# A change to a kernel

A Trainium2 kernel in Tile. Each change is traced through the code before it is run; then its result is given, and at the end why.

## The inputs

From the reference program:

~~~python
D_MODEL = 1024
BATCH = 1
SEQ = 256
DEPTH = 2
CONV_CH = D_MODEL // 2
CONV_WIDTH = 31
DIFF_QK_DIM = 64
DIFF_V_DIM = 2 * DIFF_QK_DIM
DIFF_HEADS = D_MODEL // 256
MOBA_HEAD_DIM = 64
MOBA_HEADS = D_MODEL // 128
MOBA_BLOCK = 256
MOBA_TOPK = 3
MOBA_Q_CHUNK = 32
ATTN_Q_BLOCK = 128
D_FF = 4 * D_MODEL
ROPE_THETA = 10000.0
N_BRANCHES = 3
LN_EPS = 1e-5
NEG = -1e30
DEEPNORM_ALPHA = (2.0 * DEPTH) ** 0.25
DEEPNORM_BETA = (8.0 * DEPTH) ** -0.25
COLS_CONV = 2 * CONV_CH
COLS_DIFF_QK = 2 * DIFF_HEADS * DIFF_QK_DIM
COLS_DIFF_V = DIFF_HEADS * DIFF_V_DIM
COLS_MOBA = MOBA_HEADS * MOBA_HEAD_DIM
COLS_GATE = N_BRANCHES * D_MODEL
IN_COLS = COLS_CONV + 2 * COLS_DIFF_QK + COLS_DIFF_V + 3 * COLS_MOBA + COLS_GATE
DEPTH_2 = 1
N_HEADS = 8
HEAD_DIM = 64
ATTN_WIDTH = N_HEADS * HEAD_DIM
KV_RANK = 128
IDX_HEADS = 8
IDX_DIM = 64
TOPK_MAX = 256
Q_BLOCK = 128
CHUNK = 128
GMLP_GROUPS = 4
GMLP_GROUP_DIM = 128
GMLP_WIDTH = GMLP_GROUPS * GMLP_GROUP_DIM
NUM_BUCKETS = 32
def setup_inputs(seed=0):
    out = dict(first_inputs(seed))
    for name, value in second_inputs(seed + 1).items():
        if name != "x":
            out[name + "_2"] = value
    return out
def setup_inputs(seed=0):
    import zlib
    import numpy as np
    out = dict(_drawn_inputs(seed))
    spreads = {}
    factors = {'b_gate': 5.037,
     'conv_b': 4.14,
     'conv_ln_g': 10.295,
     'conv_ln_b': 4.185,
     'lam_q1': 5.681,
     'lam_k1': 2.8,
     'lam_q2': 3.899,
     'lam_k2': 5.542,
     'diff_subln_g': 4.717,
     'b_ff1': 3.237,
     'kv_norm_g_2': 64.0,
     'ln_v_g_2': 162.52,
     'ln_v_b_2': 63.808,
     'b_spatial_2': 143.972,
     'norm1_g_2': 3.248,
     'norm2_g_2': 16.386,
     'router_group_b_2': 20.917,
     'router_expert_b_2': 50.815,
     'final_norm_g_2': 200.0,
     'rel_bias_2': 5.256}
    for name, (base, spread) in spreads.items():
        noise = np.random.default_rng([zlib.crc32(name.encode()), seed]).standard_normal(out[name].shape)
        drawn = base * np.exp(spread * noise) if base else spread * noise
        out[name] = __import__('jax').numpy.asarray(drawn.astype(out[name].dtype))
    for name, factor in factors.items():
        out[name] = (out[name] * factor).astype(out[name].dtype)
    return out
~~~

## The kernel

This version passes the check below. Parts that the changes do not touch are left out, as marked.

~~~python
import math
from contextlib import ExitStack
import numpy as np
import concourse.bass as bass
import concourse.tile as tile
from concourse import mybir
from concourse._compat import with_exitstack
F32 = mybir.dt.float32
F32R = mybir.dt.float32r
BF16 = mybir.dt.bfloat16
I32 = mybir.dt.int32
U32 = mybir.dt.uint32
AF = mybir.ActivationFunctionType
OP = mybir.AluOpType
AX = mybir.AxisListType.X
PSUM = bass.MemoryType.PSUM
T = 256
D = 1024
DEPTH = 2
NEG = -1e30
ALPHA = (2.0 * DEPTH) ** 0.25
CAP = 64
NE = 32
def _tm(w):
    k, n = w.shape
    kk = 2048 // n
    return [w[i * kk * 128:(i + 1) * kk * 128].reshape(kk, 128, n).transpose(1, 0, 2).reshape(128, 2048)
            for i in range(k // (128 * kk))]
def _fm(w):
    k, n = w.shape
    nk = k // 128
# ... lines 32 to 100 left out
def _colpack(p, second):
    parts, off = [], 0
    def put(name, a):
        nonlocal off
        full = np.zeros((128, a.shape[1]), np.float32)
# ... lines 106 to 130 left out
def _rowpack(p):
# ... lines 132 to 150 left out
    put("rb", np.concatenate([p["router_group_b_2"][0], np.full(4, -3e38, np.float32), p["router_expert_b_2"][0]]))
# ... lines 152 to 157 left out
def _constpack():
    parts, off = [], 0
    def put(name, a):
        nonlocal off
        full = np.zeros((128, a.shape[1]), np.float32)
        full[:a.shape[0]] = a
        parts.append(full)
# ... lines 165 to 182 left out
def _pack(inputs):
# ... lines 184 to 186 left out
    return {
# ... lines 188 to 194 left out
        "xt": x.reshape(2, 128, D).transpose(1, 0, 2).reshape(128, 2048),
# ... lines 196 to 198 left out
def net_kernel(ctx: ExitStack, tc: tile.TileContext, ws, wgu, wdn, cols, cols2, rows, cons, xt, xf, out, dbg=None):
    nc = tc.nc
    V, S, G, PE, SP = nc.vector, nc.scalar, nc.gpsimd, nc.tensor, nc.sync
    dbg = dbg or (lambda name, ap: None)
    cp = ctx.enter_context(tc.tile_pool(name="cp", bufs=1))
    wrp = ctx.enter_context(tc.tile_pool(name="wrp", bufs=3))
    sp = ctx.enter_context(tc.tile_pool(name="sp", bufs=2))
    wsp = ctx.enter_context(tc.tile_pool(name="wsp", bufs=6))
    up = ctx.enter_context(tc.tile_pool(name="up", bufs=16))
    pp = ctx.enter_context(tc.tile_pool(name="pp", bufs=2, space=PSUM))
    def U(name, dt=F32):
        return up.tile([128, 1024], dt, tag="u", name=name)
    def B(name, tag, dt=F32):
        return pp.tile([128, 512], dt, tag="tm" if tag == "tm" else "w", name=name, bufs=4)
    def sm(name, n, dt=F32, bufs=None):
        size, nb = next(c for c in ((96, 16), (384, 8), (512, 6)) if n <= c[0])
        t = sp.tile([128, size], dt, tag=f"s{size}", name=name, bufs=nb)
        return t[:, :n]
# ... lines 217 to 228 left out
    G.memset(wt, 0.0)
    oneb = cp.tile([128, 128], BF16, name="oneb")
    V.memset(oneb, 1.0)
    def warm(n):
        ps = B("warm", "w")
        for _ in range(n):
            PE.matmul(ps[:, 0:128], oneb, oneb, start=True, stop=True)
    warm(48)
# ... lines 237 to 247 left out
    ident = con("id", 128)
# ... lines 249 to 253 left out
    def row(name, tile_ap=None):
        o, n = _ROWS[name]
        t = U("row") if tile_ap is None else tile_ap
        SP.dma_start(t[:, :n], bass.AP(tensor=rows.tensor, offset=rows.offset + o, ap=[[0, 128], [1, n]]))
        return t[:, :n]
    def rstd(var, eps, n, scale=None):
        a = sm("rs_a", 16)
        if scale is None:
            V.tensor_scalar(a[:, :n], var, eps, None, op0=OP.add)
        else:
            V.tensor_scalar(a[:, :n], var, scale, eps, op0=OP.mult, op1=OP.add)
        r = sm("rs_r", 16, bufs=4)
        G.tensor_tensor(r[:, :n], a[:, :n], expo[:, :n], op=OP.pow)
        return r[:, :n]
    def rstd_rows(ss, eps):
        r = sm("rs_r", 16)
        G.tensor_tensor(r[:, 1:2], ss, epsd[:, 0:1] if eps == 1e-5 else epsd[:, 1:2], op=OP.add)
        G.tensor_tensor(r[:, 0:1], r[:, 1:2], expo[:, 0:1], op=OP.pow)
        return r[:, 0:1]
    def row32(name):
        r = row(name)
        S.activation(r, r, AF.Copy, scale=32.0)
# ... lines 276 to 278 left out
    ND = len(sources)
    qmap = [(u, r) for u in range(ND) for r in range(sources[u][1])]
    raws, quarts, last_low = {}, {}, []
    LA = 2
    NU0, NU1 = 5, 4
    def load(u):
        if u < ND and u not in raws:
            n = sources[u][1]
            t = wrp.tile([128, 4096], F32, tag="raw", name="raw")
            if u > 1:
                SP.dma_start(t[:, :n * 1024], sources[u][0])
            else:
                for r in range(n):
                    if u == 0 and r % 2 == 0:
                        SP.dma_start(X0[r // 2], xf[:, r * 512:(r + 2) * 512])
                    SP.dma_start(t[:, r * 1024:(r + 1) * 1024], sources[u][0][:, r * 1024:(r + 1) * 1024])
            if u == 1:
                SP.dma_start(ct, cons[:, :192])
                SP.dma_start(ct2, cons[:, 192:CW])
                SP.dma_start(pt, cols)
            raws[u] = t
# ... lines 300 to 307 stand in the diff
        raw = raws[u][:, r * 1024:(r + 1) * 1024]
# ... lines 309 to 328 stand in the diff
        xsrc += [wdn[p][:, r * 1024:(r + 1) * 1024] for r in range(4)]
    ring = ["u"] * NU0 + ["b"] * NB + ["r"] * 12 + ["wh", "wl"] * 6 + ["u"] * NU1
    xq = []
    def ahead_x(n):
        while len(xq) < min(n, len(xsrc)):
            i = len(xq)
            j = i % len(ring)
            if ring[j] == "r":
                j -= NU0 + NB
                if j % 4 == 0:
                    state["raw"] = wrp.tile([128, 4096], F32, tag="raw", name="rawx")
                t = state["raw"][:, (j % 4) * 1024:(j % 4 + 1) * 1024]
# ... lines 341 to 347 left out
            xq.append(t)
    def split2(h, l, src, scale=None):
        if scale is None:
            S.activation(h, src, AF.Copy)
            V.tensor_tensor(l, src, h.bitcast(F32), op=OP.subtract)
        else:
            S.activation(h, src, AF.Copy, scale=scale)
            V.scalar_tensor_tensor(l, src, scale, h.bitcast(F32), op0=OP.mult, op1=OP.subtract)
    class FM:
        def __init__(self, n, name):
            self.H = [U(name + "h", F32R) for _ in range(n)]
            self.L = [U(name + "l", F32R) for _ in range(n)]
        def h(self, k):
            return self.H[k // 4][:, (k % 4) * 256:(k % 4 + 1) * 256]
        def l(self, k):
            return self.L[k // 4][:, (k % 4) * 256:(k % 4 + 1) * 256]
    def mm3(o, lh, ll, rh, rl, first, last):
        PE.matmul(o, lh, rh, start=first, stop=False)
        PE.matmul(o, lh, rl, start=False, stop=False)
        PE.matmul(o, ll, rh, start=False, stop=last)
    def dense_fm(x, nt, nk, done, side=None):
        per = 1024 // (nk * 128)
        bank = None
        for q in range(nt // per):
            wh, wl = quarter()
            for j in range(per):
                n = q * per + j
                if n % 2 == 0:
                    bank = B("fm", "fm")
                o = bank[:, (n % 2) * 256:(n % 2 + 1) * 256]
                for k in range(nk):
                    c = (j * nk + k) * 128
                    mm3(o, wh[:, c:c + 128], wl[:, c:c + 128], x.h(k), x.l(k), k == 0, k == nk - 1)
                if n % 2 == 1 or n == nt - 1:
# ... lines 382 to 409 stand in the diff
                if side and k in (3, 5):
                    side()
            done(banks[0], 0)
# ... lines 413 to 437 stand in the diff
                q2.append(quarter())
                for t in range(2):
# ... lines 440 to 447 stand in the diff
            if k < nk - hold:
                for t in range(2):
                    tm_tile(x, banks[t], t, k0 + k, w[0], w[1], first and k == 0, False)
            else:
                qs.append((k, w))
                tm_tile(x, banks[0], 0, k0 + k, w[0], w[1], first and k == 0, k == nk - 1)
        if done:
            done(0)
# ... lines 456 to 496 stand in the diff
        q = [qr[64 * j:64 * j + 64, c] for j in range(2)]
        k = [kr[64 * j:64 * j + 64, c] for j in range(2)]
        mask = mneg3 if sel is None else sel
        for t, kc, masked in ((0, slice(0, 128), True), (1, slice(0, 256), True)) if sel is not None else (
                (0, slice(0, 128), True), (1, slice(0, 128), False), (1, slice(128, 256), True)):
            o = slice(t * 128 + kc.start, t * 128 + kc.stop)
            for j in range(2):
                PE.matmul(ps[j][:, o], q[j][:, t * 128:(t + 1) * 128], k[j][:, kc], start=True, stop=not masked)
            for j in range(2):
# ... lines 506 to 508 left out
    def softmax(src, sums):
        nm = sm("nm", 2, bufs=4)
        V.tensor_reduce(nm[:, 0:1], src[:, 0:128], AX, OP.max, negate=True)
        V.tensor_reduce(nm[:, 1:2], src[:, 128:384], AX, OP.max, negate=True)
        p = sm("pexp", 384, bufs=4)
        S.activation(p[:, 0:128], src[:, 0:128], AF.Exp, bias=nm[:, 0:1], accum_out=sums[:, 0:1])
        S.activation(p[:, 128:384], src[:, 128:384], AF.Exp, bias=nm[:, 1:2], accum_out=sums[:, 1:2])
        return p
    def probs_t(a):
        ps = B("pt", "at")
        PE.transpose(ps[:, 0:128], a[:, 0:128], ident)
        PE.transpose(ps[:, 128:256], a[:, 128:256], ident)
        PE.transpose(ps[:, 256:384], a[:, 256:384], ident)
        at = sm("aT", 384)
        S.activation(at, ps[:, 0:384], AF.Copy)
        return at
    def pv_fm(o, at, v, i):
        v = [[v[:, t * 512 + (2 * i + j) * 64:t * 512 + (2 * i + j + 1) * 64] for t in range(2)] for j in range(2)]
        for oc, t, ac in ((slice(0, 128), 0, slice(0, 128)), (slice(128, 256), 0, slice(128, 256)),
                          (slice(128, 256), 1, slice(256, 384))):
            for j in range(2):
                PE.matmul(o[64 * j:64 * j + 64, oc], v[j][t], at[j][:, ac],
                          start=t == 0, stop=oc.start == 0 or t == 1)
    cosn, sinn = con("cos", 256), con("sin", 256)
    def rope_done(dst, scale):
        rr = {}
        def f(bank, i):
# ... lines 536 to 546 left out
            G.tensor_tensor(r[:, 0:256], t1[:, 0:256], t2[:, 256:512], op=OP.subtract)
            G.tensor_tensor(r[:, 256:512], t1[:, 256:512], t2[:, 0:256], op=OP.add)
# ... lines 549 to 558 left out
    def step(jobs):
        if jobs:
            try:
                next(jobs[0])
            except StopIteration:
                jobs.pop(0)
    def pump_attn(n=1):
        for _ in range(n):
            step(attn_jobs)
    def pump(n=1):
        for _ in range(n):
# ... lines 570 to 572 left out
    RATES = dict(dq=(0, 2), dk=(3, 0), mq=(0, 4), mk=(2, 2), g1=(2, 4), yb=(2, 4), g2=(2, 4),
                 yc=(0, 4), g0=(2, 4), qi=(4, 0), q=(5, 0), u=(5, 0), gb=(4, 0), pb=(4, 0), ga=(4, 0))
    due = [0, 0]
    def pace(name):
        def f():
            for i, jobs in enumerate((side_jobs, attn_jobs)):
# ... lines 579 to 583 left out
    def two(*jobs):
        jobs = list(jobs)
        while jobs:
            for j in list(jobs):
                try:
                    next(j)
                except StopIteration:
                    jobs.remove(j)
                yield
# ... lines 593 to 599 left out
    tabd = tc.dram_tile([8, 128, 256], F32, name="tabd")
    def prepare():
        V.tensor_copy(identb, ident)
# ... lines 603 to 606 left out
        G.memset(expo, -0.5)
        G.memset(epsd[:, 0:1], 1e-5 * D)
        G.memset(epsd[:, 1:2], 1e-6 * D)
# ... lines 610 to 614 left out
        for l in range(DEPTH):
            lr = sm("lamr", 256)
            row(f"lam{l}", lr)
# ... lines 618 to 625 left out
            V.tensor_tensor(lam[:, l:l + 1], le[:, 0:1], le[:, 1:2], op=OP.subtract)
            V.tensor_scalar(sgc[:, l:l + 1], col(f"sg{l}"), 1.0 - li, None, op0=OP.mult)
        G.memset(hpad[:, :, 0:30], 0.0)
    arena, used = cp.tile([128, 704], F32, name="arena"), [0]
    vec = arena[:, 0:384]
    def biases():
        buck = sm("buck", 384)
        SP.dma_start(buck, cons[:, CW:])
        psb = B("vec", "at")
        PE.matmul(psb[0:8, 0:384], col("rel", 0, 8)[0:32], buck[0:32], start=True, stop=True)
        V.tensor_copy(vec[0:8], psb[0:8, 0:384])
    def bands():
        for part, m0 in enumerate((255, 127)):
            o = vec[0:8, 0:384]
            src = bass.AP(tensor=o.tensor, offset=o.offset + m0, ap=[o.ap[0], [-1, 128], [1, 128]])
            SP.dma_start(tabd[:, :, part * 128:(part + 1) * 128], src)
    R = [None, None]
    X = FM(2, "x")
    ahead(1)
    for h in range(2):
        V.tensor_copy(X.H[h], X0[h])
        V.tensor_tensor(X.L[h], X0[h], X.H[h].bitcast(F32), op=OP.subtract)
        split(2 * h)
        split(2 * h + 1)
    late = None
    for l in range(DEPTH):
# ... lines 652 to 658 left out
        dense_v(x, take_v(vd), late=late, n2=512, done2=take_v(vm))
# ... lines 660 to 666 left out
        def diff_job(part, l=l, dq=dq, dk=dk, vd=vd, yb=yb, obd=obd):
            for h in range(part, 4, 2):
                ps = scores(dq, dk, h)
                yield
                sums = sm("dsum", 4)
# ... lines 672 to 677 left out
                for t, c in ((0, slice(0, 128)), (1, slice(128, 384))):
                    S.activation(p[1][:, c], p[1][:, c], AF.Copy, scale=rc[:, 2 + t:3 + t])
                    V.scalar_tensor_tensor(a[:, c], p[0][:, c], rc[:, t:t + 1], p[1][:, c],
                                           op0=OP.mult, op1=OP.subtract)
                yield
                at = probs_t(a)
                yield
                if h % 2 == 0:
                    obd[h // 2] = B("dpv", "at")
# ... lines 687 to 690 left out
                PE.matmul(o[:, 0:128], at[:, 0:128], v0, start=True, stop=True)
                PE.matmul(o[:, 128:256], at[:, 128:256], v0, start=True, stop=False)
                PE.matmul(o[:, 128:256], at[:, 256:384], v1, start=False, stop=True)
                yield
                if h % 2 == 0:
                    continue
                c2 = slice((h // 2) * 512, (h // 2 + 1) * 512)
                osb, on, ss = sm("osb", 512), sm("on", 512), sm("oss", 4)
                S.activation(osb, ob, AF.Copy)
                for a in range(4):
                    c = slice(a * 128, (a + 1) * 128)
                    S.activation(on[:, c], osb[:, c], AF.Square, accum_out=ss[:, a:a + 1])
                r = rstd(ss, 1e-5, 4, scale=1.0 / 128)
                yield
                for a in range(4):
                    c = slice(a * 128, (a + 1) * 128)
                    S.activation(on[:, c], osb[:, c], AF.Copy, scale=r[:, a:a + 1])
                yield
                ps = B("ot", "at")
                for a in range(4):
                    PE.transpose(ps[:, a * 128:(a + 1) * 128], on[:, a * 128:(a + 1) * 128], ident)
                split2(yb.H[0][:, c2], yb.L[0][:, c2], ps, scale=sgc[:, l:l + 1])
                yield
        asb = U("asb")
        def take_a(bank, i):
            S.activation(asb[:, i * 512:(i + 1) * 512], bank, AF.Copy, scale=0.5)
# ... lines 717 to 724 left out
        def conv_job(l=l, ya=ya):
            acc = U("cacc")
            for c in range(4):
                o = acc[:, c * 256:(c + 1) * 256]
                V.tensor_scalar(o, hpad[:, c, 0:256], col(f"cw{l}", c * 31), col(f"cb{l}", c), op0=OP.mult, op1=OP.add)
                for j in range(1, 31):
                    V.scalar_tensor_tensor(o, hpad[:, c, j:j + 256], col(f"cw{l}", c * 31 + j), o,
                                           op0=OP.mult, op1=OP.add)
                    if j % 4 == 0:
                        yield
            cn = U("cn")
            for t in range(2):
                ps = B("ct", "at")
                for c in range(4):
                    PE.transpose(ps[:, c * 128:(c + 1) * 128],
                                 acc[:, c * 256 + t * 128:c * 256 + (t + 1) * 128], ident)
# ... lines 741 to 745 left out
                V.tensor_scalar(cn[:, t * 512:(t + 1) * 512], ps, mv[:, 0:1], r, op0=OP.subtract, op1=OP.mult)
                yield
            for hp in range(2):
                ps = B("cb", "at")
                for c2 in range(2):
                    for t in range(2):
                        c = hp * 2 + c2
                        PE.transpose(ps[:, c2 * 256 + t * 128:c2 * 256 + (t + 1) * 128],
                                     cn[:, t * 512 + c * 128:t * 512 + (c + 1) * 128], ident)
                th = sm("cth", 512)
                z = sm("cz", 512)
                for c2 in range(2):
                    c = hp * 2 + c2
                    s = slice(c2 * 256, (c2 + 1) * 256)
# ... lines 760 to 763 left out
                s = slice(hp * 512, (hp + 1) * 512)
                split2(ya.H[0][:, s], ya.L[0][:, s], z)
                yield
        side_jobs.append(conv_job())
        dense_fm(x, 4, 8, rope_done(dq, 0.125), pace("dq"))
        dense_fm(x, 4, 8, rope_done(dk, 1.0), pace("dk"))
        attn_jobs.append(two(diff_job(0), diff_job(1)))
# ... lines 771 to 774 left out
        def moba_job(part, mq=mq, mk=mk, vm=vm, yc=yc, obm=obm):
            for i in range(part, 4, 2):
                ps = scores(mq, mk, i)
                yield
                p = []
                for j in range(2):
                    sums, rc = sm("msum", 2), sm("mrec", 2)
                    p.append(softmax(ps[j], sums))
                    V.reciprocal(rc, sums)
                    for t, c in ((0, slice(0, 128)), (1, slice(128, 384))):
                        S.activation(p[j][:, c], p[j][:, c], AF.Copy, scale=rc[:, t:t + 1])
                    yield
                at = []
                for j in range(2):
                    at.append(probs_t(p[j]))
                    yield
                if i % 2 == 0:
                    obm[i // 2] = B("mpv", "at")
                ob = obm[i // 2]
                pv_fm(ob[:, (i % 2) * 256:(i % 2 + 1) * 256], at, vm, i)
                if i % 2 == 1:
                    s = slice((i // 2) * 512, (i // 2 + 1) * 512)
                    split2(yc.H[0][:, s], yc.L[0][:, s], ob)
                yield
        attn_jobs.append(two(moba_job(0), moba_job(1)))
        m = [U("m"), U("m")]
        M = None
        for bi, (br, y) in enumerate(((1, yb), (2, yc), (0, ya))):
            gt = [U("gt"), U("gt")]
            def take_gate(bank, i, gt=gt, br=br):
                for a in range(2):
                    n = 2 * i + a
                    S.activation(gt[n // 4][:, (n % 4) * 256:(n % 4 + 1) * 256], bank[:, a * 256:(a + 1) * 256],
                                 AF.Tanh, scale=0.5, bias=bgh[:, l * 24 + br * 8 + n:l * 24 + br * 8 + n + 1])
            dense_fm(x, 8, 8, take_gate, pace(("g1", "g2", "g0")[bi]))
# ... lines 810 to 812 left out
            else:
                drain()
                M = FM(2, "M")
            def take_y(bank, i, gt=gt, bi=bi):
# ... lines 817 to 823 left out
                if bi == 2:
                    s = slice((i % 2) * 512, (i % 2 + 1) * 512)
                    split2(M.H[i // 2][:, s], M.L[i // 2][:, s], d, scale=0.5)
            dense_fm(y, 8, 4, take_y, pace(("yb", "yc", "yc")[bi]))
        banks = [[B("acc", "tm") for _ in range(2)] for _ in range(2)]
        if l == 0:
            R = [U("r"), U("r")]
            for t in range(2):
                SP.dma_start(R[t], xt[:, t * 1024:(t + 1) * 1024])
# ... lines 833 to 853 stand in the diff
        for i in range(9):
            if i < 8:
                nh = FM(1, "hid")
                def take_h(bank, j, nh=nh, i=i):
                    r = sm("hr", 512)
                    for a in range(2):
                        n = i * 4 + 2 * j + a
                        S.activation(r[:, a * 256:(a + 1) * 256], bank[:, a * 256:(a + 1) * 256], AF.Relu,
                                     bias=col(f"bf1{l}", n))
                    V.tensor_tensor(r, r, r, op=OP.mult)
                    s = slice(j * 512, (j + 1) * 512)
                    split2(nh.H[0][:, s], nh.L[0][:, s], r)
                if i == 0:
                    pre = U("pre")
                    def take_pre(bank, t, pre=pre):
                        S.activation(pre[:, t * 512:(t + 1) * 512], bank, AF.Copy)
                    dense_v(X, take_pre, tags="w", late=late)
                    for j in range(2):
                        bank = B("pt", "w")
                        for a in range(2):
                            for t in range(2):
                                c = t * 512 + (2 * j + a) * 128
                                PE.transpose(bank[:, a * 256 + t * 128:a * 256 + (t + 1) * 128], pre[:, c:c + 128], ident)
                        take_h(bank, j)
                else:
                    dense_fm(X, 4, 8, take_h)
# ... lines 880 to 883 left out
            if i and i < 8:
                dense_rows(hid, banks, 0, 4, i == 1)
            if i < 8:
                hid = nh
        last = l == DEPTH - 1
        if last:
            par2.extend([U("p2a"), U("p2b")])
            SP.dma_start(par2[0], cols2[:, 0:1024])
            SP.dma_start(par2[1][:, :cols2.shape[1] - 1024], cols2[:, 1024:])
# ... lines 893 to 920 stand in the diff
        S.activation(b, src, AF.Copy)
        S.activation(a, src, AF.Square)
        V.tensor_scalar(a, a, 0.044715, 1.0, op0=OP.mult, op1=OP.add)
# ... lines 924 to 930 stand in the diff
    def norm_v(t):
        v = sm("gv", 512)
        gelu2(v, vn[:, t * 512:(t + 1) * 512], 512)
        st = sm("cst", 6)
        V.bn_stats(st, v)
        mv = sm("cmv", 2)
        V.bn_aggr(mv, st)
        r = rstd(mv[:, 1:2], 1e-6, 1, scale=0.25)
        rh = sm("rh", 1)
        V.tensor_scalar(rh, r, 0.5, None, op0=OP.mult)
        V.tensor_scalar(v, v, mv[:, 0:1], rh, op0=OP.subtract, op1=OP.mult)
        G.tensor_tensor(v, v, lvg, op=OP.mult)
        G.tensor_tensor(vn[:, t * 512:(t + 1) * 512], v, lvb, op=OP.add)
    ckt = U("ckt")
    cks, kit, kif, cTT = (ckt[:, i * 256:(i + 1) * 256] for i in range(4))
    witm = cp.tile([128, 16], F32, name="witm")
    Kh, v2 = U("Kh"), U("v2")
    ckss = sm("ckss", 2)
    def take_ck(bank, t):
        c = slice(t * 128, (t + 1) * 128)
        S.activation(cks[:, c], bank[:, 0:128], AF.Copy)
        S.activation(sm("cksq", 128), bank[:, 0:128], AF.Square, accum_out=ckss[:, t:t + 1])
        V.tensor_copy(kit[:, c].rearrange("p (a d) -> p a d", a=2),
# ... lines 954 to 959 stand in the diff
            c = slice(t * 128, (t + 1) * 128)
            S.activation(cks[:, c], cks[:, c], AF.Copy, scale=r[:, t:t + 1])
        yield
        yield
        ps = B("ck", "at")
        for t in range(2):
            c = slice(t * 128, (t + 1) * 128)
            PE.transpose(ps[:, t * 128:(t + 1) * 128], cks[:, c], ident)
            PE.transpose(ps[:, 256 + t * 128:256 + (t + 1) * 128], kit[:, c], ident)
        S.activation(cTT, ps[:, 0:256], AF.Copy, scale=col("kvg"))
        S.activation(kif, ps[:, 256:512], AF.Copy)
        yield
        yield
        for hp in range(2):
            ps = B("kh", "at")
            for a in range(2):
                PE.matmul(ps[:, a * 256:(a + 1) * 256], col("wuk", (hp * 2 + a) * 128, 128), cTT, start=True, stop=True)
            S.activation(Kh[:, hp * 512:(hp + 1) * 512], ps, AF.Copy)
            yield
        for t in range(2):
            ps = B("v2", "at")
            PE.matmul(ps, cTT[:, t * 128:(t + 1) * 128], col("wuv", 0, 512), start=True, stop=True)
            S.activation(v2[:, t * 512:(t + 1) * 512], ps, AF.Copy)
            yield
        G.tensor_tensor(wsm[:, 0:512].rearrange("p (g i) -> p g i", g=4),
                        col("wsp", 0, 512).rearrange("p (g i) -> p g i", g=4),
                        con("tril", 128)[:, None, :].to_broadcast([128, 4, 128]), op=OP.mult)
        for t in range(2):
            norm_v(t)
            yield
    side_jobs.append(ckv_job())
    qif, qf = U("qif"), U("qf")
    selm = Y(192).bitcast(BF16)
    def take_to(dst, scale=1.0):
        def f(bank, i):
            S.activation(dst[:, i * 512:(i + 1) * 512], bank, AF.Copy, scale=scale)
        return f
    dense_fm(x, 4, 8, take_to(qif), pace("qi"))
    def index_job():
        acc = U("iacc")[:, :384]
        for i in range(4):
            ps = [B("ix", "tm"), B("ix", "tm")]
# ... lines 1002 to 1007 left out
            for j in range(2):
# ... lines 1009 to 1011 left out
                for t, cc in ((0, slice(0, 128)), (1, slice(128, 384))):
# ... lines 1013 to 1017 left out
                yield
        V.tensor_tensor(acc[:, 0:128], acc[:, 0:128], con("mneg", 128), op=OP.add)
        V.tensor_tensor(acc[:, 256:384], acc[:, 256:384], con("mneg", 128), op=OP.add)
        for r in range(8):
            for cc in (slice(0, 128), slice(128, 384)):
# ... lines 1023 to 1025 left out
            yield
        V.tensor_scalar(acc, acc, -2e38, NEG, op0=OP.is_gt, op1=OP.mult)
        V.tensor_tensor(selm, acc, mneg3, op=OP.add)
        yield
    side_jobs.append(index_job())
# ... lines 1031 to 1036 left out
    def gmlp_job():
        for gp in range(2):
            ps = B("sp", "at")
            for a in range(2):
                g = gp * 2 + a
                for t in range(2):
                    PE.matmul(ps[:, a * 256 + t * 128:a * 256 + (t + 1) * 128],
                              vn[:, t * 512 + g * 128:t * 512 + (g + 1) * 128], wsm[:, g * 128:(g + 1) * 128],
                              start=True, stop=True)
            v = sm("gv", 512)
            V.tensor_tensor(v.rearrange("p (g t i) -> p g t i", g=2, t=2), ps.rearrange("p (g t i) -> p g t i", g=2, t=2),
                            bsr[:, gp * 256:(gp + 1) * 256].rearrange("p (g i) -> p g i", g=2)[:, :, None, :]
                            .to_broadcast([128, 2, 2, 128]), op=OP.add)
            s = slice(gp * 512, (gp + 1) * 512)
            V.tensor_tensor(v, v, uf[:, s], op=OP.mult)
            split2(yb2.H[0][:, s], yb2.L[0][:, s], v, scale=0.5)
            yield
    ob2 = {}
    def attn2_job(part0):
        for i in range(part0, 4, 2):
            ps = scores(qf, Kh, i, selm)
            s = [sm("s2", 384), sm("s2", 384)]
            for j in range(2):
                for part in range(3):
                    cc = slice(part * 128, (part + 1) * 128)
                    V.tensor_tensor(s[j][:, cc], ps[j][:, cc], bandv[part][:, 2 * i + j, :], op=OP.add)
            yield
            p = []
            for j in range(2):
                sums, rc = sm("msum", 2), sm("mrec", 2)
                p.append(softmax(s[j], sums))
                V.reciprocal(rc, sums)
                for t, cc in ((0, slice(0, 128)), (1, slice(128, 384))):
                    S.activation(p[j][:, cc], p[j][:, cc], AF.Copy, scale=rc[:, t:t + 1])
                yield
            at = []
            for j in range(2):
                at.append(probs_t(p[j]))
                yield
            if i % 2 == 0:
                ob2[i // 2] = B("mpv", "at")
            ob = ob2[i // 2]
            pv_fm(ob[:, (i % 2) * 256:(i % 2 + 1) * 256], at, v2, i)
            if i % 2 == 1:
                sl = slice((i // 2) * 512, (i // 2 + 1) * 512)
                split2(ya2.H[0][:, sl], ya2.L[0][:, sl], ob)
            yield
    side_jobs.insert(0, gmlp_job())
    side_jobs.append(two(attn2_job(0), attn2_job(1)))
    m = [U("m"), U("m")]
    for bi, y in enumerate((yb2, ya2)):
# ... lines 1088 to 1091 left out
        if bi == 1:
            drain()
            M = FM(2, "M")
            ahead_x(NU0 + NB)
        def take_y2(bank, i, gt=gt, bi=bi):
# ... lines 1097 to 1100 left out
            else:
                V.scalar_tensor_tensor(g, g, 1.0, bank, op0=OP.add, op1=OP.mult)
                V.tensor_tensor(d, d, g, op=OP.add)
                s = slice((i % 2) * 512, (i % 2 + 1) * 512)
                split2(M.H[i // 2][:, s], M.L[i // 2][:, s], d, scale=0.5)
        dense_fm(y, 8, 4, take_y2, pace("pb") if bi == 0 else None)
    banks = [[B("acc", "tm") for _ in range(2)] for _ in range(2)]
    n2r = row32("n2g")
    hF = [U("hF"), U("hF")]
    hm = [[sm("hm", 512) for _ in range(2)] for _ in range(2)]
    yb4 = [[None, None], [None, None]]
    psl, psn = B("lg", "at"), B("pos", "at")
    rbr = row("rb", sm("rbr", 40))
# ... lines 1114 to 1128 left out
    def route(t):
# ... lines 1130 to 1138 left out
        o2 = tiny("o2", 32)
        V.tensor_scalar(o2, con("iota", 32), ex[:, 1:2], None, op0=OP.is_equal)
        V.scalar_tensor_tensor(selb[:, t], con("iota", 32), ex[:, 0:1], o2, op0=OP.is_equal, op1=OP.add)
        PE.matmul(psn[:, t * 32:(t + 1) * 32], trib, selb[:, t], start=True, stop=t == 0)
        if t:
            PE.matmul(psn[:, 32:64], oneb, selb[:, 0], start=False, stop=True)
            PE.matmul(psn[:, 64:96], oneb, selb[:, 0], start=True, stop=False)
            PE.matmul(psn[:, 64:96], oneb, selb[:, 1], start=False, stop=True)
        V.scalar_tensor_tensor(posm[:, t], psn[:, t * 32:(t + 1) * 32], 1.0, selb[:, t], op0=OP.add, op1=OP.mult)
        parts[t] = (lg, gm, me, em)
    def rms2(t):
# ... lines 1150 to 1156 stand in the diff
            c = slice(h * 512, (h + 1) * 512)
            V.scalar_tensor_tensor(hm[t][h], r2[:, c], rs, n2r[:, c], op0=OP.mult, op1=OP.mult)
# ... lines 1159 to 1165 stand in the diff
                      start=k == 0, stop=k == 7)
        route(t)
        one_hot(sr0, 0, t)
    def one_hot(sr, g, t):
        V.tensor_tensor(sr[:, t * 256:(t + 1) * 256].rearrange("p (e s) -> p e s", e=4),
                        con("iota", 64)[:, None, :].to_broadcast([128, 4, 64]),
                        posm[:, t, g * 4:(g + 1) * 4][:, :, None].to_broadcast([128, 4, 64]), op=OP.is_equal)
    sr0 = sm("sr", 512, F32R)
    dense_rows(M, banks, 0, 8, True, rms2)
    cov = cp.tile([128, 64], F32, name="cov").rearrange("p (t c) -> p t c", t=2)
    cmi = cp.tile([128, 1], I32, name="cmi")
    cparts = cp.tile([128, 2, 3, 32], BF16, name="cparts")
    def weights():
        for t in range(2):
            lg, gm, me, em = parts[t]
            nm, gs, e, ge = tiny("nm", 2), tiny("gs", 2), tiny("e", 32), tiny("ge", 4)
            V.tensor_scalar(nm[:, 0:1], gm[:, 0:1], -1.0, None, op0=OP.mult)
            V.tensor_scalar(nm[:, 1:2], em[:, 0:1], -1.0, None, op0=OP.mult)
            S.activation(ge, lg[:, 0:4], AF.Exp, bias=nm[:, 0:1], accum_out=gs[:, 0:1])
            S.activation(e, me, AF.Exp, bias=nm[:, 1:2])
            V.scalar_tensor_tensor(e, e, 1.0, selb[:, t], op0=OP.mult, op1=OP.mult, accum_out=gs[:, 1:2])
# ... lines 1187 to 1190 left out
        V.scalar_tensor_tensor(cov, pos, float(CAP), comb, op0=OP.is_ge, op1=OP.mult)
        V.tensor_reduce(nm[:, 0:1], psn[:, 64:96], AX, OP.max)
        V.tensor_copy(cmi, nm[:, 0:1])
        ch = two_tiles("ch")
        V.tensor_scalar(ch, comb, 0.5, None, op0=OP.mult)
        for i in range(3):
            V.tensor_copy(cparts[:, :, i, :], ch)
            if i < 2:
                V.tensor_tensor(ch, ch, cparts[:, :, i, :], op=OP.subtract)
    hH = [U("hH", F32R), U("hH", F32R)]
    hL = [U("hL", F32R), U("hL", F32R)]
    for t in range(2):
        for h in range(2):
            s = slice(h * 512, (h + 1) * 512)
            split2(hH[t][:, s], hL[t][:, s], hm[t][h])
    def gather(g):
# ... lines 1207 to 1214 left out
        G.tensor_copy(sb, sr.bitcast(F32))
        xg = XG
        for k2 in range(4):
            ps = B("ga", "at")
            for kk in range(2):
                c = slice((k2 * 2 + kk) * 128, (k2 * 2 + kk + 1) * 128)
                o = ps[:, kk * 256:(kk + 1) * 256]
# ... lines 1222 to 1227 left out
            else:
                S.activation(dst, ps, AF.Copy)
            yield
        pc = B("cs", "at")
# ... lines 1232 to 1240 left out
        pst = B("pst", "at", BF16)
# ... lines 1242 to 1246 left out
        S.activation(st, pst, AF.Copy)
# ... lines 1248 to 1251 left out
    def gate_up(p):
        xg, cs, st = G_[p // 2]
        p2 = p % 2
        ps = B("gu", "fm")
# ... lines 1256 to 1270 left out
    def turn(p):
        th = HF[p]
        ps = B("ht", "at")
        for c in range(2):
            PE.transpose(ps[:, c * 128:(c + 1) * 128], th[:, c * 128:(c + 1) * 128], ident)
        hf = sm("hf", 256)
        S.activation(hf, ps[:, 0:256], AF.Copy)
        HF[p] = hf
    def down(p):
        hf, st = HF.pop(p), G_[p // 2][2]
        o2 = []
        for half in range(2):
            ps = B("dn", "fm")
# ... lines 1284 to 1289 left out
            split2(oh, ol, ps)
            o2.append((oh, ol))
        for half in range(2):
            for t in range(2):
                lh = st[:, (p % 2) * 256 + t * 128:(p % 2) * 256 + (t + 1) * 128]
                for i in range(2):
                    PE.matmul(yb4[t][half], lh, o2[half][i], start=False, stop=i == 1 and p == NP - 1)
    side_jobs.append(gather(0))
# ... lines 1298 to 1300 left out
    for p in range(NP):
        if p % 2 == 1 and p + 1 < NP:
            side_jobs.append(gather(p // 2 + 1))
# ... lines 1304 to 1311 left out
    with tc.If(rv >= CAP + 1):
        pso = B("cvt", "at")
        for t in range(2):
            PE.transpose(pso[0:32, t * 128:(t + 1) * 128], cov[:, t, :], ident)
        cvt = sm("cvt", 256)
        V.tensor_copy(cvt[0:32], pso[0:32, 0:256])
        hF = [U("hF"), U("hF")]
# ... lines 1319 to 1330 left out
            wd = wrp.tile([128, 4096], F32, tag="raw", name="wdo")
            SP.dma_start(wd, wdn[bass.ds(i, 1)].rearrange("o p c -> p (o c)"))
            for a in range(2):
                w = wrp.tile([128, 4096], F32, tag="raw", name="wgo")
# ... lines 1335 to 1359 left out
    for t in range(2):
        ss = sm("fss", 3)
# ... lines 1362 to 1370 left out
def kernel(**inputs):
# ... lines 1372 to 1376 left out
    for name, a in packed.items():
        a = np.ascontiguousarray(a)
        arrays[f"in_{name}"] = a
        args.append(nc.dram_tensor(f"in_{name}", a.shape, mybir.dt.from_np(a.dtype), kind="ExternalInput").ap())
    args.append(nc.dram_tensor("out_0", (1, T, D), F32, kind="ExternalOutput").ap())
# ... lines 1382 to 1385 left out
~~~

## The check

Each version is built for the chip and then run in the instruction-level simulator with its race detector on. The run must end, and the outputs must be finite and agree with the reference within bounds. A version can fail by a data race, a semaphore race, a deadlock, NaN or inf, wrong values, a read of memory that it has not written, or a refusal by the build. The simulator fills memory that was never written with NaN and refuses most reads of bytes that still belong to an earlier tile. Tile gives a tile its slot at its first write; tiles of one tag take their slots in the order in which the code first writes them, while other ready work may be reordered; a deadlock over slots is found when the kernel is built.

## Change 1, to the kernel above

~~~diff
--- before.py
+++ after.py
@@ -300,8 +300,8 @@
     def ahead(u):
         for i in range(u + 1):
             load(i)
-    def split(q):
-        if q in quarts or q >= len(qmap):
+    def split_h(q):
+        if q in quarts or q < state["q"] or q >= len(qmap):
             return
         u, r = qmap[q]
         ahead(u)
@@ -309,20 +309,28 @@
         wh = wsp.tile([128, 1024], F32R, tag="wh", name="wh")
         wl = wsp.tile([128, 1024], F32R, tag="wl", name="wl")
         S.activation(wh, raw, AF.Copy)
+        quarts[q] = [wh, wl, raw]
+    def split_l(q):
+        if q not in quarts or quarts[q][2] is None:
+            return
+        wh, wl, raw = quarts[q]
+        quarts[q][2] = None
         i = V.tensor_tensor(wl, raw, wh.bitcast(F32), op=OP.subtract)
         if q == 3:
             last_low.append(i)
-        quarts[q] = (wh, wl)
+    def split(q):
+        split_h(q)
+        split_l(q)
     state = {"q": 0}
-    def quarter():
+    def quarter(la=LA):
         q = state["q"]
-        state["q"] += 1
         ahead(qmap[q][0] + 2)
         if qmap[q][0] + 2 >= ND:
             ahead_x(NU0 + NB + 4 * (qmap[q][0] + 3 - ND))
-        for i in range(LA + 1):
+        for i in range(la + 1):
             split(q + i)
-        return quarts.pop(q)
+        state["q"] += 1
+        return quarts.pop(q)[:2]
     xsrc = []
     for p in range(NE // 2):
         xsrc += [wgu[2 * p + a][:, r * 1024:(r + 1) * 1024] for r in range(4) for a in range(2)]
@@ -382,28 +390,35 @@
                     done(bank, n // 2)
             if side:
                 side()
-    def tm_tile(x, banks, t, k, wh, wl, first, last):
+    def tm_tile(x, banks, t, k, wh, wl, first, last, j0=0):
         s = slice(t * 128, (t + 1) * 128)
-        for j, b in enumerate(banks):
+        for j, b in enumerate(banks, j0):
             c = slice(j * 512, (j + 1) * 512)
             PE.matmul(b, x.h(k)[:, s], wh[:, c], start=first, stop=False)
             PE.matmul(b, x.h(k)[:, s], wl[:, c], start=False, stop=False)
             PE.matmul(b, x.l(k)[:, s], wh[:, c], start=False, stop=last)
     def dense_v(x, done, side=None, tags="tm", late=None, n2=0, done2=None):
         banks = [B("tm", tags), B("tm", tags)]
-        qs = [quarter() for _ in range(4)]
-        def go(t, ks, which, first, last, o=None, qs=qs, per=2):
+        def go(t, ks, which, first, last, o=None, q2=None, per=2):
             s = slice(t * 128, (t + 1) * 128)
             n = 1024 // per
             for i, k in enumerate(ks):
                 c = slice((k % per) * n, (k % per + 1) * n)
                 for j, (xl, wl) in enumerate(which):
-                    PE.matmul(banks[t] if o is None else o, (x.l(k) if xl else x.h(k))[:, s], qs[k // per][wl][:, c],
+                    PE.matmul(banks[t] if o is None else o, (x.l(k) if xl else x.h(k))[:, s],
+                              (qs if q2 is None else q2)[k // per][wl][:, c],
                               start=first and i + j == 0,
                               stop=last and i == len(ks) - 1 and j == len(which) - 1)
         lo, hi = range(4), range(4, 8)
         every = [(0, 0), (0, 1), (1, 0)]
+        per = 1024 // n2 if n2 else 0
+        def second(la=LA):
+            o2 = [B("tm2", tags)[:, :n2] for _ in range(2)]
+            q2 = [quarter(la)]
+            go(0, range(per), every, True, False, o2[0], q2, per)
+            return o2, q2
         if late is None:
+            qs = [quarter() for _ in range(4)]
             for k in range(8):
                 for t in range(2):
                     go(t, [k], every, k == 0, k == 7)
@@ -413,25 +428,43 @@
             done(banks[1], 1)
             if side:
                 side()
+            if n2:
+                o2, q2 = second()
         else:
+            g0, g1, long, region = late
+            q0 = state["q"]
+            ahead(qmap[q0][0] + 2)
+            for i in range(4):
+                split_h(q0 + i)
+            next(g1), next(g1)
+            if long:
+                next(g1)
+            next(g0), next(g0)
+            if not long:
+                next(g1)
+            next(g0, None)
+            qs = [quarts[q0 + i] for i in range(4)]
             go(0, range(8), [(0, 0)], True, False)
             go(0, range(8), [(1, 0)], False, False)
-        if n2:
-            per = 1024 // n2
-            o2 = [B("tm2", tags)[:, :n2] for _ in range(2)]
-            q2 = [quarter()]
-            go(0, range(per), every, True, False, o2[0], q2, per)
-        if late is not None:
-            late()
+            next(g1), next(g1)
+            for i in range(4):
+                split_l(q0 + i)
+                quarts.pop(q0 + i)
+            state["q"] += 4
+            if long:
+                o2, q2 = second(0)
+            next(g1), next(g1)
             go(0, range(8), [(0, 1)], False, True)
+            done(banks[0], 0)
+            next(g1, None)
             go(1, lo, [(0, 0), (0, 1)], True, False)
-            done(banks[0], 0)
             go(1, lo, [(1, 0)], False, False)
             go(1, hi, [(0, 0), (0, 1)], False, False)
             go(1, hi, [(1, 0)], False, True)
             done(banks[1], 1)
-            if side:
-                side()
+            region.__exit__(None, None, None)
+            if n2 and not long:
+                o2, q2 = second()
         if n2:
             go(1, range(per), every, True, False, o2[1], q2, per)
             for q in range(1, 8 // per):
@@ -440,8 +473,8 @@
                     go(t, range(q * per, (q + 1) * per), every, False, q == 8 // per - 1, o2[t], q2, per)
             for t in range(2):
                 done2(o2[t], t)
-    def dense_rows(x, banks, k0, nk, first, done=None):
-        hold = 4 if done else 0
+    def dense_rows(x, banks, k0, nk, first, done=None, gen=None, long=False):
+        hold = 4 if done or gen else 0
         qs = []
         for k in range(nk):
             w = quarter()
@@ -456,41 +489,66 @@
             for k, w in qs:
                 tm_tile(x, banks[1], 1, k0 + k, w[0], w[1], first and k == 0, k == nk - 1)
             return done(1)
-    def norm_rows(z, eps, sums, g, b):
-        ss = sm("nss", 1)
-        dump = U("dump")
+        if gen:
+            region = tc.manual_schedule()
+            region.__enter__()
+            g0, g1 = gen(0), gen(1)
+            for _ in range(5):
+                next(g0)
+            for j, b in enumerate(banks[1]):
+                for k, w in qs:
+                    tm_tile(x, [b], 1, k0 + k, w[0], w[1], first and k == 0, k == nk - 1, j)
+            return g0, g1, long, region
+    def norm_steps(t, R, banks, X, g, b, keep, n1r=None):
+        halves = (slice(0, 512), slice(512, 1024))
+        z, zs = U("z"), sm("zs", 2)
+        for h in range(2):
+            V.scalar_tensor_tensor(z[:, halves[h]], R[t][:, halves[h]], ALPHA, banks[t][h], op0=OP.mult, op1=OP.add,
+                                   accum_out=zs[:, h:h + 1])
+            yield
+        nm, ss = sm("nnm", 1), sm("nss", 2)
+        V.tensor_scalar(nm, zs[:, 0:1], zs[:, 1:2], -1.0 / D, op0=OP.add, op1=OP.mult)
+        S.activation(sm("dump", 512).bitcast(BF16), z, AF.Square, bias=nm, accum_out=ss[:, 0:1])
         y = U("xn")
-        halves = (slice(0, 512), slice(512, 1024))
-        if sums is None:
-            S.activation(dump, z, AF.Square, accum_out=ss)
-            r = rstd_rows(ss, eps)
+        V.scalar_tensor_tensor(y, z, nm, g, op0=OP.add, op1=OP.mult)
+        r = rstd_rows(ss[:, 0:1], 1e-5)
+        yield
+        for c in halves:
+            V.scalar_tensor_tensor(y[:, c], y[:, c], r, b[:, c], op0=OP.mult, op1=OP.add)
+        yield
+        xn = y
+        if n1r is not None:
+            S.activation(sm("dump", 512).bitcast(BF16), y, AF.Square, accum_out=ss[:, 1:2])
+            r = rstd_rows(ss[:, 1:2], 1e-6)
+        yield
+        if n1r is not None:
+            xn = U("xn")
             for c in halves:
-                V.scalar_tensor_tensor(y[:, c], z[:, c], r, g[:, c], op0=OP.mult, op1=OP.mult)
-        else:
-            nm = sm("nnm", 1)
-            V.tensor_scalar(nm, sums[:, 0:1], sums[:, 1:2], -1.0 / D, op0=OP.add, op1=OP.mult)
-            S.activation(dump, z, AF.Square, bias=nm, accum_out=ss)
-            V.scalar_tensor_tensor(y, z, nm, g, op0=OP.add, op1=OP.mult)
-            r = rstd_rows(ss, eps)
-            for c in halves:
-                V.scalar_tensor_tensor(y[:, c], y[:, c], r, b[:, c], op0=OP.mult, op1=OP.add)
-        return y
-    def to_fm(xn, t, x, full=None):
+                V.scalar_tensor_tensor(xn[:, c], y[:, c], r, n1r[:, c], op0=OP.mult, op1=OP.mult)
+        yield
+        at = lambda a: a.rearrange("p (k t) -> p k t", k=4)[:, :, t * 128:(t + 1) * 128]
+        p3 = []
         for h in range(2):
             ps = B("tr", "at")
             for kk in range(4):
-                k = 4 * h + kk
-                src = xn[:, k * 128:(k + 1) * 128] if full is None else xn[h][:, kk * 128:(kk + 1) * 128]
-                PE.transpose(ps[:, kk * 128:(kk + 1) * 128], src, ident)
+                PE.transpose(ps[:, kk * 128:(kk + 1) * 128], xn[:, (4 * h + kk) * 128:(4 * h + kk + 1) * 128], ident)
+            p3.append(ps.rearrange("p (k t) -> p k t", k=4))
+            S.activation(at(X.H[h]), p3[h], AF.Copy)
+        yield
+        for h in range(2):
+            V.tensor_tensor(at(X.L[h]), p3[h], at(X.H[h]).bitcast(F32), op=OP.subtract)
+        keep(t, y)
+    def to_fm(xn, t, full):
+        for h in range(2):
+            ps = B("tr", "at")
+            for kk in range(4):
+                PE.transpose(ps[:, kk * 128:(kk + 1) * 128], xn[h][:, kk * 128:(kk + 1) * 128], ident)
             p3 = ps.rearrange("p (k t) -> p k t", k=4)
             at = lambda a: a.rearrange("p (k t) -> p k t", k=4)[:, :, t * 128:(t + 1) * 128]
-            if full is not None:
-                if h:
-                    V.tensor_copy(at(full[h]), p3)
-                else:
-                    S.activation(at(full[h]), p3, AF.Copy)
+            if h:
+                V.tensor_copy(at(full[h]), p3)
             else:
-                split2(at(x.H[h]), at(x.L[h]), p3)
+                S.activation(at(full[h]), p3, AF.Copy)
     def scores(qr, kr, i, sel=None):
         ps = [B("sc", "tm"), B("sc", "tm")]
         c = slice(i * 256, (i + 1) * 256)
@@ -833,21 +891,10 @@
         X = FM(2, "x")
         g1, b1, bf = row32(f"l1g{l}"), row(f"l1b{l}"), row(f"bf2{l}")
         V.tensor_scalar(bf, bf, 1.0 / ALPHA, None, op0=OP.mult)
-        def ln1(t, banks=banks, X=X, R=R, g1=g1, b1=b1, bf=bf):
-            z, zs = U("z"), sm("zs", 2)
-            for h in range(2):
-                c = slice(h * 512, (h + 1) * 512)
-                V.scalar_tensor_tensor(z[:, c], R[t][:, c], ALPHA, banks[t][h],
-                                       op0=OP.mult, op1=OP.add, accum_out=zs[:, h:h + 1])
-            xn = norm_rows(z, 1e-5, zs, g1, b1)
-            def rest():
-                to_fm(xn, t, X)
-                R[t] = U("r")
-                G.tensor_tensor(R[t], xn, bf, op=OP.add)
-            if t:
-                return rest
-            rest()
-        late = dense_rows(M, banks, 0, 8, True, ln1)
+        def keep1(t, y, R=R, bf=bf):
+            R[t] = U("r")
+            G.tensor_tensor(R[t], y, bf, op=OP.add)
+        late = dense_rows(M, banks, 0, 8, True, gen=lambda t: norm_steps(t, R, banks, X, g1, b1, keep1))
         dbg(f"r1_{l}", R)
         banks = [[B("acc", "tm") for _ in range(2)] for _ in range(2)]
         hid = None
@@ -893,28 +940,12 @@
         X = FM(2, "x")
         g2, b2 = row32(f"l2g{l}"), row(f"l2b{l}")
         n1r = row32("n1g") if last else None
-        def ln2(t, banks=banks, X=X, R=R, g2=g2, b2=b2, n1r=n1r):
-            z, zs = U("z"), sm("zs", 2)
-            for h in range(2):
-                c = slice(h * 512, (h + 1) * 512)
-                V.scalar_tensor_tensor(z[:, c], R[t][:, c], ALPHA, banks[t][h], op0=OP.mult, op1=OP.add,
-                                       accum_out=zs[:, h:h + 1])
-            R[t] = norm_rows(z, 1e-5, zs, g2, b2)
-            xn = R[t] if n1r is None else norm_rows(R[t], 1e-6, None, n1r, None)
-            if t:
-                return lambda: to_fm(xn, t, X)
-            if n1r is not None:
-                warm(24)
-            to_fm(xn, t, X)
-        late = dense_rows(hid, banks, 0, 4, False, ln2)
+        def keep2(t, y, R=R):
+            R[t] = y
+        late = dense_rows(hid, banks, 0, 4, False, gen=lambda t: norm_steps(t, R, banks, X, g2, b2, keep2, n1r),
+                          long=last)
         dbg(f"r2_{l}", R)
     x = X
-    wsm = U("wsm")
-    band = [U("band") for _ in range(2)]
-    bandv = [b.rearrange("p (h c) -> p h c", c=128) for b in band]
-    for part in range(2):
-        S.dma_start(bandv[part], tabd[:, :, part * 128:(part + 1) * 128].rearrange("h p c -> p h c"))
-    bandv.append(bandv[0])
     def gelu2(dst, src, n):
         a = sm("ge1", 512)[:, :n]
         b = sm("ge2", 512)[:, :n]
@@ -924,7 +955,6 @@
         V.tensor_tensor(a, a, b, op=OP.mult)
         S.activation(a, a, AF.Tanh, scale=math.sqrt(2.0 / math.pi))
         V.scalar_tensor_tensor(dst, a, 1.0, b, op0=OP.add, op1=OP.mult)
-    lvg, lvb, bsr = row("lvg"), row("lvb"), row("bs")
     vn = U("vn")
     def take_gv(bank, t):
         S.activation(vn[:, t * 512:(t + 1) * 512], bank, AF.Copy)
@@ -954,6 +984,13 @@
                       bank[:, 128:192][:, None, :].to_broadcast([128, 2, 64]))
         V.tensor_scalar(witm[:, t * 8:(t + 1) * 8], bank[:, 192:200], (8 ** -0.5) * (64 ** -0.5), None, op0=OP.mult)
     dense_v(x, take_gv, late=late, n2=256, done2=take_ck)
+    lvg, lvb, bsr = row("lvg"), row("lvb"), row("bs")
+    wsm = U("wsm")
+    band = [U("band") for _ in range(2)]
+    bandv = [b.rearrange("p (h c) -> p h c", c=128) for b in band]
+    for part in range(2):
+        S.dma_start(bandv[part], tabd[:, :, part * 128:(part + 1) * 128].rearrange("h p c -> p h c"))
+    bandv.append(bandv[0])
     def ckv_job():
         r = rstd(ckss, 1e-6, 2, scale=1.0 / 128)
         for t in range(2):
@@ -1150,7 +1187,7 @@
         r2 = U("r")
         for h in range(2):
             V.tensor_tensor(r2[:, h * 512:(h + 1) * 512], banks[t][h], R[t][:, h * 512:(h + 1) * 512], op=OP.add)
-        ss, dump = sm("nss", 1), U("dump")
+        ss, dump = sm("nss", 1), sm("dump", 512).bitcast(BF16)
         S.activation(dump, r2, AF.Square, accum_out=ss)
         rs = rstd_rows(ss, 1e-6)
         for h in range(2):
@@ -1159,7 +1196,7 @@
         for h in range(2):
             yb4[t][h] = B("yacc", "tm")
             PE.matmul(yb4[t][h], ident, r2[:, h * 512:(h + 1) * 512], start=True, stop=False)
-        to_fm(hm[t], t, None, full=hF)
+        to_fm(hm[t], t, hF)
         for k in range(8):
             PE.matmul(psl[:, t * 40:(t + 1) * 40],
                       hF[k // 4][:, (k % 4) * 256 + t * 128:(k % 4) * 256 + (t + 1) * 128], col("rw", k * 40, 40),
~~~

### Trace

1. The diff in order.
   - `split` becomes `split_h` (ACT writes `wh`) and `split_l` (DVE writes `wl`); `quarts[q]` becomes a three-item list; `quarter(la)` advances `state["q"]` last.
   - `tm_tile` gains `j0`; `dense_v` gets `second()` and a late branch driven by generators `g0`, `g1`.
   - `dense_rows` gains `gen` and opens `tc.manual_schedule()`.
   - `norm_rows` and the split form of `to_fm` become `norm_steps`; `dump` moves from tag `u` to `s512`, as bf16.
   - `ln1`/`ln2` become `keep1`/`keep2`; `warm(24)` goes.
   - `lvg`, `lvb`, `bsr`, `wsm` and `band` move below the second net's first `dense_v`.
   - `rms2` takes `dump` from `s512`.

2. Quarter bookkeeping: can a quarter be split twice or handed out without its low part? On the ordinary path `split(q + i)` runs both halves. A second call stops at `q in quarts`, and `split_l` stops at `quarts[q][2] is None`. The late branch runs `split_h(q0 + i)` for four, later `split_l` and `quarts.pop`, then `state["q"] += 4`. The next quarter is q0+4, and `q < state["q"]` blocks re-splitting. `quarter` returns `[:2]`, so `wh, wl = quarter()` unpacks. The late `qs` holds three-item lists, indexed only by 0 or 1.

3. `wh`/`wl` slots, six each. Entering the late branch, `dense_rows` holds q0-4..q0-1 (`hold = 4`), and LA=2 already split q0 and q0+1: six slots full. `split_h(q0+2)` needs the slot of q0-4. Its last readers are the `tm_tile(x, [b], 1, ...)` matmuls, emitted in `dense_rows` before `return g0, g1, long, region`. Those wait on nothing emitted later. `wl` of q0+2 is first written by `split_l`, before `[(0, 1)]` reads it. `second(0)` then needs only q0+4, so at most five are live. No cycle.

4. Raw slots, three. `ahead(qmap[q0][0] + 2)` loads u0+2 into the slot of u0-1, whose quarters are below q0 and fully split. Deferring `split_l` keeps u0 alive longer; could a load need it first? With four-quarter units, q0..q0+3 reach at most u0+1, already loaded. In `second(0)` the load of u0+3 follows all four `split_l`. The `sources` list is left out, so very short units cannot be excluded, but nothing printed makes these four quarters span four units.

5. Generator steps. `norm_steps` has seven yields: z half 0, z half 1, mean/square/y/rstd, y affine, second rstd, second xn, transposes with H; the tail is L and `keep`. `dense_rows` runs five of `g0`. The late branch adds two, then `next(g0, None)` finishes it: X.H and X.L for t=0 exist before `go(0, ...)`. For `g1`: two, one (either order for `long`), two, two, then `next(g1, None)`: eight. `go(1, lo, ...)` follows it. All X columns are written before being read.

6. PSUM tag `tm`, four slots, all held by `acc`. `g0` steps 1 and 2 read `banks[0]`, `g1` steps 1 and 2 read `banks[1]`, all emitted before `go(0, range(8), [(0, 0)], True, False)`. In the long case first writes are `dense_v`'s bank 0, `o2[0]`, bank 1, `o2[1]`: four tiles for four freed slots. The open group in bank 0 while `o2[0]` starts: the Trainium skill's PSUM page says a starting matmul clears bits over its own bank only, and these are separate banks.

7. Tag `w` when `take_pre` uses `tags="w"`: order is tr0, tr1 of `g0`, `banks[0]`, tr0, tr1 of `g1`, `banks[1]`. The fifth needs the first, released by the X.L subtraction in `g0`'s tail, emitted earlier. The sixth needs the second, likewise released. `done(banks[0], 0)` evacuates before bank 1 is written. Closed.

8. Late-bound names. `gen=lambda t: norm_steps(t, R, banks, X, ...)` is called inside `dense_rows`, so the generator objects keep that `banks`, although `banks` is rebound to the FFN accumulators before `g1` resumes. `keep1` replaces only `R[0]` before `g1` reads `R[1]`; `g1`'s first two steps read the old `R[1]`, as intended. `late` is a four-tuple wherever it is used.

9. Arithmetic. z, `nm`, square with bias `nm`, `(z+nm)*g`, then `*r + b` match the removed code. The `n1r` path computes `y*r*n1r` with eps 1e-6, as `norm_rows(..., None)` did. `ss[:, 0:1]` and `ss[:, 1:2]` are separate fp32 accumulators; the bf16 dump is never read. `sm("dump", 512).bitcast(BF16)` is 1024 bf16 columns, matching z. The DVE instructions take one PSUM input each.

10. `go` rewiring. Positional calls `go(t, ks, every, f, l, o2[t], q2, per)` match the new signature. With `q2=None` it uses the closure `qs`, bound in both branches. `o2`, `q2` are bound once in each n2 case: after the late-None path, in `long`, or after the region exit. `enumerate(banks, j0)` gives column offset j*512 for `[b]`, so the weight half matches its bank.

11. Tag `s512`, six slots, in `rms2`: dump, hm00, hm01, `sr0`, dump, hm10, hm11. Live at once are four `hm` and `sr0`: five, as each `dump` is done before the `hm` of its `t` are written. The first dump is free after its one activation, so hm11 finds a slot. It fits.

12. Tag `u` inside the last region: `par2` 2, R 2, rows 3, `hid` 2 make 9; z0, y0, z1, y1, xn0 bring 14, less z0, z1, both old R and `hid` by the time X's four arrive. Below 16. The moved rows and bands come after the region, where z, xn, g2, b2 and n1r are done; `norm_v`, `ckv_job`, `gmlp_job` and `attn2_job`, the readers, are created later still. `take_gv` and `take_ck` read none of them. The sum over the rest of the second net cannot be formed, but its steady set is not enlarged.

13. Fixed order in the region: does any engine wait on something behind it? ACT's `split_h` waits on PE matmuls ahead; `g1`'s DVE steps wait on the same matmuls; PE's `go(0)` waits on ACT/DVE steps of `g0` already emitted. Lines 652–658 lie inside a region and are left out.

14. The riskiest accesses are the late `wh` writes and the `s512` fit; the `tm_tile` calls before the return, and the single reader-less dump, close them. Remaining doubt is the unseen `sources` and region rules. The forecast is a pass.

Verdict before the run: it passes the check (chance of passing: 74 in 100).

### Result

The version passed the check.

## Why change 1 passed

A near version deadlocked:

~~~text
DeadlockException: Deadlock detected!
Tile wh_9247 (needed by I-9249, InstActivation from kernel.py::311) is waiting for a slot of tag 'wh' (without tag= or offset=, a tile's tag is its name) of pool 'wsp' (bufs=6); all of that tag's slots are held by wh_9096, wh_9106, wh_9173, wh_9176, wh_9239, wh_9243.
Tile raw_9523 (needed by I-9524, InstDMACopy from kernel.py::289) is waiting for a slot of tag 'raw' (without tag= or offset=, a tile's tag is its name) of pool 'wrp' (bufs=3); all of that tag's slots are held by raw_9171, raw_9237, raw_9378.
If the tiles on a line above must be live at the same time, raise bufs= for their tag or give some of them another tag.
[cut]
~~~

From that version to this one:

~~~diff
--- before.py
+++ after.py
@@ -413,7 +413,7 @@
         every = [(0, 0), (0, 1), (1, 0)]
         per = 1024 // n2 if n2 else 0
-        def second():
+        def second(la=LA):
             o2 = [B("tm2", tags)[:, :n2] for _ in range(2)]
-            q2 = [quarter()]
+            q2 = [quarter(la)]
             go(0, range(per), every, True, False, o2[0], q2, per)
             return o2, q2
@@ -453,5 +453,5 @@
             state["q"] += 4
             if long:
-                o2, q2 = second()
+                o2, q2 = second(0)
             next(g1), next(g1)
             go(0, range(8), [(0, 1)], False, True)
~~~

The tightest place is `second()` inside the `long` late branch. There `wh` of q0 to q0+3 must stay live: `go(1, lo, ...)` and `go(1, hi, ...)` read them, and both are written after `o2, q2 = second(0)`. That leaves two of the six `wh` slots.

With `la=0`, `for i in range(la + 1)` splits only q0+4, so five are live. With LA = 2, as in the near version, it splits q0+4, q0+5 and q0+6: seven tiles for `bufs=6`.

The message fits: six `wh` tiles hold the tag and `wh_9247` waits, needed by `I-9249`, an InstActivation, likely `S.activation(wh, raw, AF.Copy)` for q0+6. The first slot would come free only after `go(1, ...)`. That reads X columns which `g1` still has to write, partly through later activations (`S.activation(at(X.H[h]), p3[h], AF.Copy)`), so the wait closes on itself. The wait of `raw_9523` is likely downstream, since raw slots come free through later splits.

The rule, a slot at first write and a deadlock found at build, is the stated Tile behaviour and the message. When not `long`, `second()` follows `go(1, ...)` and the region's exit.

On a chip. No chip run of this version is shown, and a pass in the simulator leaves that open.

The trace in hindsight. The forecast was right. Step 3 decided it: "`second(0)` then needs only q0+4, so at most five are live" recounts as four plus one. It did not say that `go(1, ...)`, written later, keeps the four alive. Step 14 credits the late `wh` writes to the `tm_tile` calls, which close `split_h(q0+2)` and `split_h(q0+3)`. Two side remarks are false, though neither conclusion falls. Step 12 says that `norm_v` is created after the moved rows, but `def norm_v(t)` stands above `dense_v(x, take_gv, ...)`; it is safe because `lvg` and `lvb` are looked up only when `ckv_job` calls it. Step 8 puts the `keep1` of `R[0]` before `g1` reads `R[1]`; in the late branch `next(g1), next(g1)` come before `next(g0, None)`, so it comes after.

Steps 4 and 13 rested on left-out lines (`sources`, and those before `dense_v` inside the region), and step 12 on a `u` sum that could not be fully formed. The pass settles these for the build and simulator.

To carry over. When a prefetching call moves ahead of the last readers of tiles already held in a fixed order, count the held tiles plus the whole lookahead against the tag's `bufs`, and check whether the readers that free a slot depend on work written after the call.
